# A change to a kernel

A Trainium2 kernel in raw Bass. Each change is traced through the code before it is run; then its result is given, and at the end why.

## The inputs

From the reference program:

~~~python
D_MODEL = 1024
BATCH = 1
SEQ = 1024
DEPTH = 2
DEC_BATCH = 8
DEC_SEQ = 16
PAST_LEN = 1024
CHUNK = 64
N_META = 16
Q_BLOCK = 128
ROPE_THETA = 10000.0
MIX_WIDTH = D_MODEL
MLA_HEADS = 8
MLA_Q_LORA = 256
MLA_KV_LORA = 128
MLA_NOPE = 64
MLA_ROPE = 32
MLA_V = 64
MLA_OUT = MLA_HEADS * MLA_V
SWA_HEADS = 8
SWA_KV_HEADS = 2
SWA_HEAD_DIM = 64
SWA_GROUP = SWA_HEADS // SWA_KV_HEADS
SWA_OUT = SWA_HEADS * SWA_HEAD_DIM
WINDOW = 128
BAND_CHUNKS = WINDOW // CHUNK
D_FF = ((8 * D_MODEL + 3 * 256 - 1) // (3 * 256)) * 256
IN_SPLITS = (MLA_Q_LORA,
             MLA_Q_LORA + MLA_KV_LORA,
             MLA_Q_LORA + MLA_KV_LORA + MLA_ROPE,
             MLA_Q_LORA + MLA_KV_LORA + MLA_ROPE + SWA_OUT,
             MLA_Q_LORA + MLA_KV_LORA + MLA_ROPE + SWA_OUT + SWA_KV_HEADS * SWA_HEAD_DIM)
IN_WIDTH = IN_SPLITS[-1] + SWA_KV_HEADS * SWA_HEAD_DIM
ALPHA = (2.0 * DEPTH) ** 0.25
BETA = (8.0 * DEPTH) ** -0.25
MLA_SCALE = (MLA_NOPE + MLA_ROPE) ** -0.5
~~~

The reference program's inputs, by name, type and shape:

~~~text
x_prompt: float32 [1, 1024, 1024]
x_sample: float32 [8, 16, 1024]
cache_mla_ckv: float32 [2, 8, 1040, 128]
cache_mla_krope: float32 [2, 8, 1040, 32]
cache_swa_k: float32 [2, 8, 144, 2, 64]
cache_swa_v: float32 [2, 8, 144, 2, 64]
meta_tokens: float32 [16, 1024]
in_ln_g: float32 [1024]
in_ln_b: float32 [1024]
w_in: float32 [2, 1024, 1184]
mla_q_norm_g: float32 [2, 256]
mla_w_uq: float32 [2, 256, 8, 96]
mla_kv_norm_g: float32 [2, 128]
mla_w_uk: float32 [2, 128, 8, 64]
mla_w_uv: float32 [2, 128, 8, 64]
swa_sinks: float32 [2, 8]
out_norm_mla_g: float32 [2, 512]
out_norm_swa_g: float32 [2, 512]
w_out: float32 [2, 1024, 1024]
ln1_g: float32 [2, 1024]
ln1_b: float32 [2, 1024]
ffn_w_gate: float32 [2, 1024, 2816]
ffn_w_up: float32 [2, 1024, 2816]
ffn_w_down: float32 [2, 2816, 1024]
ln2_g: float32 [2, 1024]
ln2_b: float32 [2, 1024]
~~~

## The kernel

This version passes the check below. Parts that the changes do not touch are left out, as marked.

~~~python
from contextlib import ExitStack
import numpy as np
import concourse.bass as bass
from concourse import mybir
F32 = mybir.dt.float32
F32R = mybir.dt.float32r
ALU = mybir.AluOpType
ACT = mybir.ActivationFunctionType
AX = mybir.AxisListType
P = 128
L = 2
D = 1024
KD = D // P
SEQ = 1024
NB = 8
NS = 16
META = 16
CH = 64
PAST = 1024
WIN = 128
HEADS = 8
QL = 256
LAT = 128
ROPE = 32
HD = 64
KVH = 2
# ... lines 27 to 31 left out
SAMPLE = SEQ
METAROW = SEQ + NB * NS
# ... lines 34 to 39 left out
CKEYS = META + PAST
WKEYS = META + WIN
# ... lines 42 to 50 left out
MLA_SCALE = (64 + ROPE) ** -0.5
# ... lines 52 to 55 left out
BANK = 512
def rows(t):
    return META if t == TILES - 1 else P
def cols(t):
    return slice(t * P, t * P + rows(t))
def place_of(h):
    return (h % 2) * (HEADS // 2) + h // 2
# ... lines 63 to 69 left out
TAIL = 2 * BANK
# ... lines 71 to 145 left out
        todo, at = merged(j + 1), window[j]
# ... lines 147 to 189 left out
def program(nc, X, LNP, ROT, W_IN, QKVG, W_UQ, W_UK, W_UV, SINKS, MIXG, W_OUT, LN1, W_FF,
# ... lines 191 to 195 left out
    with ExitStack() as ctx:
        names = {}
        def S(name):
            if name not in names:
                names[name] = ctx.enter_context(nc.semaphore(name))
            return names[name]
# ... lines 202 to 204 left out
        class Map:
            def __init__(self, at):
                self.at = at
            def __call__(self, name, shape, dt=F32):
                free = int(np.prod(shape[1:])) * 4
                t = nc.alloc_sbuf_tensor_at(name, shape, dt, offset=self.at)
                self.at += (free + 31) // 32 * 32
                assert self.at <= top, (name, self.at, top)
                return t
        m = Map(start)
        ident = m("ident", [P, P])
# ... lines 216 to 227 left out
        wo_at = (top - 2 * KD * D * 4) // 32 * 32
# ... lines 229 to 235 stand in the diff
        wuq_at = m.at
# ... lines 237 to 243 left out
        KR1 = m("KR1", [P, CKEYS], F32R)
# ... lines 245 to 255 left out
        kv1 = m("kv1", [P, LAT + ROPE])
# ... lines 257 to 259 left out
        rot = [m(f"rot{i}", [P, 192]) for i in range(2)]
# ... lines 261 to 267 stand in the diff
        sqTs = m("sqTs", [P, SWA_H * P], F32R)
        junkA = m("junkA", [P, QL + LAT])
        assert late_a.at <= raw_at + 4 * INW
        m.at = max(m.at, common + 3 * KD * TOK * 4)
        winh = m("winh", [P, KD, INW], F32R)
        winl = m("winl", [P, KD, INW], F32R)
        m = Map(after_kv)
# ... lines 275 to 308 left out
        VB = m("VB", [CH + META, 4, 2, KVH, V66], F32R)
# ... lines 310 to 316 left out
        den = m("den", [P, SWA_H])
# ... lines 318 to 324 stand in the diff
        ol9 = [m(f"ol9{i}", [P, HEADS, META], F32R) for i in range(2)]
# ... lines 326 to 334 left out
        sinkT = m("sinkT", [P, 5])
        nsink = m("nsink", [P, 1])
        assert m.at <= common + 2 * KD * TOK * 4
# ... lines 338 to 365 stand in the diff
        m = Map(pt_at)
        qrest = m("qrest", [P, 4, QT])
        qnh = m("qnh", [P, 4, QT], F32R)
        qnl = m("qnl", [P, 4, QT], F32R)
# ... lines 370 to 376 stand in the diff
        rotB = [m(f"rotB{i}", [rows(8 + i), 2 * ROPE]) for i in range(2)]
        assert m.at <= raw_at + 4 * INW
        m = Map(raw_at + 4 * INW)
        wukl = m("wukl", [P, 4, P], F32R)
        wukh = m("wukh", [P, 4, P], F32R)
        m = Map(common)
# ... lines 383 to 385 left out
        m = Map(wo_at)
        wouth = m("wouth", [P, KD, D], F32R)
        woraw = Map(m.at)("woraw", [P, KD, D])
        woutl = m("woutl", [P, KD, D], F32R)
        m = Map(keys_at)
        mt = m("mt", [P, D])
        hc = m("hc", [P, D])
# ... lines 393 to 400 stand in the diff
        x1 = m("x1", [P, D])
        m.at = dv_at
        mT = [[m(f"mT{i}{a}", [P, KD, P], F32R) for a in "hl"] for i in range(2)]
        mTh, mTl = ([x[a] for x in mT] for a in range(2))
        assert m.at <= wo_at
        m = Map(common)
        m.at = after_x
# ... lines 408 to 419 left out
        PS = ctx.enter_context(nc.psum_tensor("PS", [P, 8 * BANK], F32))
        Sb = [PS[:, 3 * BANK * i:3 * BANK * (i + 1)] for i in range(2)]
        Tb = [PS[:, (6 + i) * BANK:(7 + i) * BANK] for i in range(2)]
        OO = PS[:, 6 * BANK:8 * BANK]
        YB = [PS[:, (2 + 2 * i) * BANK:(4 + 2 * i) * BANK] for i in range(2)]
        block = ctx.enter_context(nc.Block())
        def f(ap):
            return ap.bitcast(F32)
# ... lines 428 to 458 left out
        def load_split(sp, l, which, part=slice(None)):
# ... lines 460 to 489 left out
        def ln_apply(dve, q, x, y, gb, r):
            dve.scalar_tensor_tensor(out=y[0:r, :], in0=x[0:r, :], scalar=mv[q % 2][0:r, 0:1], in1=gb[0:r, 0:D],
                                     op0=ALU.subtract, op1=ALU.mult).then_inc(S("ln_norm"), 1)
            dve.wait_ge(S("ln_root"), q + 1)
            dve.wait_ge(S("ln_norm"), q + 1)
            dve.scalar_tensor_tensor(out=y[0:r, :], in0=y[0:r, :], scalar=rstd[q % 2][0:r, 0:1], in1=gb[0:r, D:2 * D],
                                     op0=ALU.mult, op1=ALU.add).then_inc(S("ln_out"), 1)
# ... lines 497 to 521 left out
        def load_params(sp, l, which):
            for dst, src in small_loads(l, which):
                sp.dma_start(dst, src).then_inc(S("params_in"), 16)
        def params(eng, key):
            eng.wait_ge(S("params_in"), 16 * param_count[key])
# ... lines 527 to 536 left out
        def QN(l, i):
            return 2 * l + i
# ... lines 539 to 581 left out
        def q_rope_at(i):
            return PS[0:rows(8 + i), (4 + i) * BANK:(4 + i) * BANK + HEADS * ROPE]
# ... lines 584 to 587 left out
            return ap[:, :].rearrange("p (k j n) -> p k j n", k=2, n=META)[:, :, 2 * step:2 * step + 2]
        def q_latent_meta_from(step):
# ... lines 590 to 596 stand in the diff
            return ap.rearrange("p h (c n) -> p h c n", c=NB)
        def q_to(flat, t):
            if t == 9:
                return flat[:, 0:P].rearrange("p (h n) -> p h n", n=META)
            return flat[:, :].rearrange("p (c h n) -> p h c n", c=NB, h=HEADS)
# ... lines 602 to 637 left out
        def band_loads(t):
# ... lines 639 to 642 left out
            for c in ([0, 1] if t == 0 else [2] if t == 1 else [2 * t - 1, 2 * t]):
                r0 = CH * (c % 2)
# ... lines 645 to 660 left out
        def _(sp):
# ... lines 662 to 669 left out
            for l in range(L):
# ... lines 671 to 702 left out
                for x, (which, j) in enumerate(PASSES):
                    if which == "W" and j + 2 < 8:
                        sp.wait_ge(S("b_pv"), F(l, "pv", LAST_STEP[x]) + 1)
# ... lines 706 to 717 left out
                def stream_keys(b):
                    i = b % 2
                    sem = S(f"dm_in{i}")
                    if b == 1:
                        sp.wait_ge(S("qa"), 2 * (l + 1))
                        sp.wait_ge(S("qr"), 2 * (l + 1))
# ... lines 724 to 731 stand in the diff
                def stream_values(b):
                    i = b % 2
                    r0 = SAMPLE + NS * b
                    sem = S(f"ds_in{i}")
                    if b >= 2:
                        sp.wait_ge(S("pv"), U(l, b - 2) + 1)
# ... lines 738 to 755 stand in the diff
                stream_values(0)
# ... lines 757 to 766 left out
                sp.dma_start(mixg[:, :], MIXG[l:l + 1, :].to_broadcast([P, D])).then_inc(S("mixg_in"), 16)
# ... lines 768 to 771 left out
                barrier(sp, phase_no(l, "E"))
# ... lines 773 to 817 left out
        def _(pool):
            pool.memset(half[:, :], -0.5).then_inc(S("set"), 1)
            pool.memset(ident[:, :], 0.0).then_inc(S("set"), 1)
# ... lines 821 to 830 left out
            for l in range(L):
# ... lines 832 to 834 left out
                for t in range(TILES):
# ... lines 836 to 840 left out
                    pool.dma_start(KVS[l, cols(t), 0:LAT + ROPE], kv1[0:r, :]).then_inc(S("kv_out"), 16)
# ... lines 842 to 888 left out
                def keys_lo(b):
                    i = b % 2
                    pool.wait_ge(S("dm_hi"), l * NB + b + 1)
                    pool.tensor_tensor(dkl[i][:, :], dkraw[i][:, :], f(dkh[i][:, :]), ALU.subtract)
                    pool.wait_ge(S("dm_lo"), l * NB + b + 1)
                    pool.tensor_tensor(dsh[i][:, :, 1, :], dsraw[i][:, :, :], f(dsh[i][:, :, 0, :]), ALU.subtract)\
                        .then_inc(S("dm_rest"), 1)
# ... lines 896 to 904 stand in the diff
                    r0 = METAROW if n == NB else SAMPLE + NS * n
                    dst = MIX[r0:r0 + NS, 512:1024].rearrange("t (h d) -> h t d", d=HD)
# ... lines 907 to 911 left out
                def mix_root(t):
                    r = rows(t)
                    pool.wait_ge(S("c_mse"), A(l, t) + 1)
                    pool.tensor_tensor(mrs[t % 2][0:r, :], mse[t % 2][0:r, :], half[0:r, 0:1].to_broadcast([r, 2]),
                                       ALU.pow).then_inc(S("c_root"), 1)
                keys_lo(0)
                keys_lo(1)
                w_out_lo(0)
                w_out_lo(1)
                for n in range(UNITS + 2):
                    if 1 <= n <= NB:
                        values_lo(n - 1)
                    if n + 2 < NB:
                        keys_lo(n + 2)
# ... lines 926 to 934 left out
                barrier(pool, phase_no(l, "E"))
# ... lines 936 to 973 left out
        def _(act):
            split_hi(act, 0, "A")
            barrier(act, 1)
            for l in range(L):
# ... lines 978 to 985 left out
                def z_out(t, i):
# ... lines 987 to 993 left out
                    if i == 0:
                        act.activation(junkA[0:r, 0:QL], Sb[0][0:r, 0:QL], ACT.Square, scale=QL ** -0.5,
                                       accum_out=ms[t % 2][0:r, 0:1])
                        ins = act.activation(junkA[0:r, QL:QL + LAT], Sb[0][0:r, QL:QL + LAT], ACT.Square,
                                             scale=LAT ** -0.5, accum_out=ms[t % 2][0:r, 1:2])
                    ins.then_inc(S("a_zs"), 1)
                def stack_hi(t):
# ... lines 1001 to 1009 left out
                    kr = kv1[0:r, LAT:LAT + ROPE].rearrange("p (a d) -> p a d", a=1)
                    if t != 8:
                        act.wait_ge(S("vs_out"), 16 * (9 * l + min(t, 8)))
                        act.activation(vst[0:r, 0, :], zs[0:r, SV0:INW], ACT.Copy)
                        for i in (0, 5):
                            ins = act.activation(krn[0:r, i:i + 3:2, :], kr.to_broadcast([r, 2, ROPE]), ACT.Copy)
                    if is_frames(t):
                        late = lateK[:, 8 - t:16 - t].rearrange("p (a n) -> p a n", a=1)
                        ins = act.activation(krn[:, 1:4:2, 1:9], late.to_broadcast([P, 2, 8]), ACT.Copy)
                        ins.then_inc(S("a_stack_hi"), 1)
                        return
# ... lines 1021 to 1027 stand in the diff
                def post_hi(t):
                    r = rows(t)
                    act.wait_ge(S("a_post1"), A(l, t) + 1)
                    b5 = Sb[1][:, 1024:1536].rearrange("p (k n) -> p k n", n=P)
                    if is_frames(t):
                        act.activation(cqT[:, 0, :, cols(t)], b5[:, 0:2, :], ACT.Copy)
                        act.activation(ckvTh[:, key_cols(t)], b5[:, 2, :], ACT.Copy)
                        act.activation(KR1[:, key_cols(t)], b5[:, 3, :], ACT.Copy).then_inc(S("a_post_hi"), 1)
# ... lines 1036 to 1040 left out
                        act.activation(sqTs[:, 0:512], Tb[1][:, :], ACT.Copy, scale=SWA_SCALE).then_inc(S("a_post_hi2"), 1)
                        return
                    if t == 9:
# ... lines 1044 to 1050 stand in the diff
                def post_sq(t):
                    if is_frames(t):
                        return
                    act.wait_ge(S("a_post2"), AS(l, t) + 1)
                    act.activation(q_to(sqTs, t)[:, 4:8], q_from(Sb[1][:, 1024:1536], t), ACT.Copy, scale=SWA_SCALE)\
# ... lines 1056 to 1081 left out
                def frames_hi(u):
# ... lines 1083 to 1109 left out
                    elif k == "qs":
# ... lines 1111 to 1119 left out
                        act.activation(qrs2[:, :, :, 0:ROPE], x, ACT.Copy, scale=MLA_SCALE).then_inc(S("b_item_hi"), 1)
# ... lines 1121 to 1137 left out
                    elif k == "st":
                        r = i % RINGS
                        act.wait_ge(S("b_st"), q + 1)
                        if i >= RINGS:
                            act.wait_ge(S("b_pv"), F(l, "pv", i - RINGS) + 1)
# ... lines 1143 to 1145 left out
                    elif k == "ox":
                        x = u["x"]
                        act.wait_ge(S("b_pv"), F(l, "pv", u["n"]) + 1)
# ... lines 1149 to 1151 left out
                for u in FRAMES:
                    frames_hi(u)
# ... lines 1154 to 1176 stand in the diff
                        act.activation(streams_of(qlh[0])[:, j:HEADS:4], by_stream(q_latent_pair(j)[:, :, 0:P]), ACT.Copy)
                    act.activation(q_latent_meta(qlh[1], step), q_latent_meta_from(step), ACT.Copy).then_inc(S("qb_hi"), 1)
# ... lines 1179 to 1185 stand in the diff
                    act.wait_ge(S("bias"), U(l, n) + 1)
# ... lines 1187 to 1191 left out
                    act.activation(eed[i][:, 0:1], sinkT[:, 4:5], ACT.Exp, bias=nbs[i][:, 0:1])
                    for g in range(KVH):
# ... lines 1194 to 1202 left out
                def out_hi(n):
                    act.wait_ge(S("pv"), U(l, n) + 1)
# ... lines 1205 to 1208 left out
                def mix_sq(t):
                    r = rows(t)
                    act.wait_ge(S("mt_in"), 16 * (A(l, t) + 1))
                    for i in range(2):
                        ins = act.activation(junkC[0:r, 512 * i:512 * i + 512], mt[0:r, 512 * i:512 * i + 512], ACT.Square,
                                             scale=512 ** -0.5, accum_out=ms[t % 2][0:r, i:i + 1])
                    ins.then_inc(S("c_ms"), 1)
                def mix_hi(t):
# ... lines 1217 to 1219 left out
                        act.wait_ge(S("c_y"), A(l, t - 2) + 1)
# ... lines 1221 to 1234 stand in the diff
                w_out_hi(0)
                q_turned(1)
                w_out_hi(1)
                for n in range(UNITS + 2):
                    if 1 <= n <= NB:
                        values_hi(n - 1)
                    if n + 2 < NB:
                        keys_hi(n + 2)
# ... lines 1243 to 1255 left out
                act.wait_ge(S("oa"), QN(l, 1) + 1)
                act.activation(mixo[1][:, :], YB[1][0:META, 512:1024], ACT.Copy).then_inc(S("oa_out"), 1)
                barrier(act, phase_no(l, "E"))
# ... lines 1259 to 1273 left out
                for k in range(KD):
                    if k < 4:
                        w_hi(act, l, k, k % 3, k, W_ITEMS * l + k)
                    act.activation(acc[:, k, :], f(xh[:, k, :]), ACT.Copy, scale=ALPHA).then_inc(S("f_acc0"), 1)
# ... lines 1278 to 1321 left out
                for t in range(TILES):
# ... lines 1323 to 1327 left out
                    act.activation(xo[t % 2][0:r, :], Sb[t % 2][0:r, 0:1024], ACT.Copy).then_inc(S("d_xo"), 1)
# ... lines 1329 to 1332 left out
        def _(dve):
# ... lines 1334 to 1350 left out
            for l in range(L):
# ... lines 1352 to 1357 left out
                def rotate(out, x, ta, tb, cs, sn, r, n, half_n, sems, items):
# ... lines 1359 to 1364 left out
                    dve.tensor_tensor(tb[:, :, half_n:w], x[:, :, 0:half_n], s2, ALU.mult).then_inc(S(sems[0]), 1)
# ... lines 1366 to 1403 left out
                def stack_lo(t):
                    r = rows(t)
                    dve.wait_ge(S("a_stack_hi"), A(l, t) + 1)
                    kr = kv1[0:r, LAT:LAT + ROPE].rearrange("p (a d) -> p a d", a=1)
                    if t != 8:
                        dve.tensor_tensor(vst[0:r, 1, :], zs[0:r, SV0:INW], f(vst[0:r, 0, :]), ALU.subtract)
                        ins = dve.tensor_tensor(krn[0:r, 4:7:2, :], kr.to_broadcast([r, 2, ROPE]),
                                                f(krn[0:r, 0:1, :]).to_broadcast([r, 2, ROPE]), ALU.subtract)
                    if is_frames(t):
                        ins.then_inc(S("a_stack_lo"), 1)
# ... lines 1414 to 1420 stand in the diff
                       .then_inc(S("a_stack_lo"), 1)
                def post_lo(t):
                    r = rows(t)
                    dve.wait_ge(S("a_post_hi"), A(l, t) + 1)
                    b5 = Sb[1][:, 1024:1536].rearrange("p (k n) -> p k n", n=P)
                    if is_frames(t):
                        dve.tensor_tensor(cqT[:, 1, :, cols(t)], b5[:, 0:2, :], f(cqT[:, 0, :, cols(t)]), ALU.subtract)
                        dve.tensor_tensor(ckvTl[:, key_cols(t)], b5[:, 2, :], f(ckvTh[:, key_cols(t)]), ALU.subtract)
# ... lines 1429 to 1465 left out
                dve.tensor_scalar(nsinkB[:, :], sinkAll[:, 4:P * 5:NS * 5], -1.0, None, ALU.mult).then_inc(S("b_nsink"), 1)
                def frames_lo(u):
# ... lines 1468 to 1490 left out
                    elif k == "qn":
                        s = u["m"] % 2
                        dve.wait_ge(S("b_item_hi"), by_act(l, u))
                        dve.scalar_tensor_tensor(out=QNl[s][:, :], in0=bank_of(u, 0), scalar=MLA_SCALE, in1=f(QNh[s][:, :]),
                                                 op0=ALU.mult, op1=ALU.subtract).then_inc(S("b_item_lo"), 1)
# ... lines 1496 to 1590 left out
                    elif k == "ox":
                        x = u["x"]
                        dve.wait_ge(S("b_pv"), F(l, "pv", u["n"]) + 1)
# ... lines 1594 to 1596 left out
                    elif k == "ot":
# ... lines 1598 to 1620 left out
                        by = rc[x % 2][:, :].rearrange("p (h t d) -> p h t d", h=2, d=1).to_broadcast([P, 2, HALF, HD])
                        dve.tensor_tensor(out, got[:, :, :, 0:HD], by, ALU.mult).then_inc(S("b_item_lo"), 1)
# ... lines 1623 to 1642 stand in the diff
                    dve.wait_ge(S("q_in"), 16 * 6 * (l + 1))
                    x = q_rope_at(i).rearrange("p (h d) -> p h d", d=ROPE)
                    rotate(qr_all[i][:, :, :], x, qra[i][:, :, :], qrb[i][:, :, :], rotB[i][:, 0:ROPE],
                           rotB[i][:, ROPE:2 * ROPE], r, HEADS, ROPE // 2, ("qa_rot", "qa_rope"), q)
                def q_nope_lo(half):
                    a, b = q_nope_halves(half)
                    m = slice(2 * half, 2 * half + 2)
                    dve.wait_ge(S("qa_hi"), QN(l, half) + 1)
                    dve.scalar_tensor_tensor(out=qrest[:, m, :], in0=a, scalar=MLA_SCALE, in1=f(qnh[:, m, :]),
                                             op0=ALU.mult, op1=ALU.subtract).then_inc(S("qa_rest"), 1)
# ... lines 1653 to 1663 stand in the diff
                        dve.tensor_tensor(streams_of(qll[0])[:, j:HEADS:4], by_stream(q_latent_pair(j)[:, :, 0:P]),
                                          streams_of(f(qlh[0][:, :]))[:, j:HEADS:4], ALU.subtract)
                    dve.tensor_tensor(q_latent_meta(qll[1], step), q_latent_meta_from(step),
                                      q_latent_meta(f(qlh[1][:, :]), step), ALU.subtract).then_inc(S("qb_lo"), 1)
                def bias(n):
# ... lines 1669 to 1677 left out
                    dve.wait_ge(S("nsink"), l + 1)
                    dve.wait_ge(S("mx"), q + 1)
                    dve.tensor_tensor(nbs[i][:, 0:1], mx2[i][:, 1:2], nsink[:, 0:1], ALU.min).then_inc(S("bias"), 1)
                def inverse(n):
# ... lines 1682 to 1688 left out
                    dve.tensor_scalar(Pb[i][:, c], Pb[i][:, c], rin[n % 4][:, 0:1], None, ALU.mult).then_inc(S("pnorm"), 1)
# ... lines 1690 to 1709 left out
                def mix_norm(t):
# ... lines 1711 to 1721 left out
                    for i in range(2):
                        ins = dve.scalar_tensor_tensor(out=mn[0:r, 512 * i:512 * i + 512],
# ... lines 1724 to 1726 left out
                                                       op0=ALU.mult, op1=ALU.mult)
                    ins.then_inc(S("c_mixn"), 1)
                def mix_lo(t):
                    r = rows(t)
                    dve.wait_ge(S("c_mh"), A(l, t) + 1)
                    dve.tensor_tensor(mTl[t % 2][:, :, 0:r], heads(Sb[0][:, 0:1024], r), f(mTh[t % 2][:, :, 0:r]),
                                      ALU.subtract).then_inc(S("c_ml"), 1)
                def w_out_lo(k):
                    dve.wait_ge(S("wo_hi"), KD * l + k + 1)
# ... lines 1736 to 1757 stand in the diff
                        bias(n + 1)
# ... lines 1759 to 1769 left out
                dve.wait_ge(S("oa"), QN(l, 0) + 1)
                dve.tensor_copy(mixo[0][:, :], YB[1][:, 0:512]).then_inc(S("oa_out0"), 1)
                barrier(dve, phase_no(l, "E"))
                def residual(t):
# ... lines 1774 to 1781 left out
                    dve.scalar_tensor_tensor(out=x1[0:r, :], in0=hc[0:r, :], scalar=ALPHA, in1=YB[t % 2][0:r, :],
                                             op0=ALU.mult, op1=ALU.add).then_inc(S("c_res"), 1)
# ... lines 1784 to 1805 left out
                for k in range(KD):
# ... lines 1807 to 1811 left out
                    dve.scalar_tensor_tensor(out=acc[:, k, :], in0=f(xl[:, k, :]), scalar=ALPHA, in1=acc[:, k, :],
                                             op0=ALU.mult, op1=ALU.add).then_inc(S("f_acc"), 1)
                def hidden(j, c):
                    for i in range(3):
# ... lines 1816 to 1818 left out
                        dve.tensor_tensor(g, u_bank(i), g, ALU.mult).then_inc(S("f_hid"), 1)
# ... lines 1820 to 1853 left out
        def _(pe):
# ... lines 1855 to 1858 left out
            pe.wait_ge(S("set"), set_no("ident"))
            pe.wait_ge(S("t_zero"), 4)
            barrier(pe, 1)
            for l in range(L):
# ... lines 1863 to 1881 left out
                def post(t):
# ... lines 1883 to 1890 left out
                    for k in range(2):
                        pe.transpose(Sb[1][:, 1024 + k * P:1024 + k * P + r], cqn[0:r, k * P:k * P + P], i)
                    pe.transpose(Sb[1][:, 1280:1280 + r], kv1[0:r, 0:LAT], i)
                    if is_frames(t):
                        pe.transpose(Sb[1][:, 1408:1408 + r], f(krn[0:r, 0:4, :]).rearrange("p a d -> p (a d)"), i)
                        pe.transpose(Tb[0][:, 0:P], f(krn[0:r, 4:8, :]).rearrange("p a d -> p (a d)"), i)
                        pe.transpose(Tb[0][:, P:2 * P], zr[0:r, 8:10, :].rearrange("p a d -> p (a d)"), i)
                        for k in range(4):
# ... lines 1899 to 1905 stand in the diff
                    for k in range(4):
# ... lines 1907 to 1909 left out
                def post_queries(t):
# ... lines 1911 to 1913 left out
                    i = ident[0:r, 0:r]
# ... lines 1915 to 1947 left out
                def frames_pe(u):
# ... lines 1949 to 2001 left out
                    elif k == "mx":
# ... lines 2003 to 2009 left out
                        toks, keys = slice(P * u["tl"], P * u["tl"] + P), slice(u["c0"], u["c1"])
                        both_heads(lambda h: bank_of(u, h)[:, 0:u["c1"] - u["c0"]],
                                   [(lambda r, h: QNh[s][r, toks], lambda r, h: KNh[b][r, keys]),
                                    (lambda r, h: QR1[s][r, toks], lambda r, h: KR1[r, keys])]).then_inc(S("b_item"), 1)
# ... lines 2014 to 2035 left out
                    elif k == "st" and u["which"] == "M":
# ... lines 2037 to 2045 left out
                        keys = slice(*key_range(u["k"]))
                        kk, c0 = step_shape(u)
                        c = slice(c0, BANK)
                        both_heads(lambda h: bank_of(u, h)[0:kk, c],
                                   [(lambda r, h: KNh[b][r, keys], lambda r, h: QNh[s][r, c]),
# ... lines 2051 to 2053 left out
                                    (lambda r, h: KR2[r, keys], lambda r, h: QR2[s][r, c])]).then_inc(S("b_st"), 1)
# ... lines 2055 to 2125 left out
                def q_latent(step):
                    pe.wait_ge(S("qa_lo"), QN(l, step) + 1)
# ... lines 2128 to 2130 left out
                                          (lambda r, h: wukh[r, j, :], lambda r, h: qnl[r, j, :]),
                                          (lambda r, h: wukl[r, j, :], lambda r, h: qnh[r, j, :])])
# ... lines 2133 to 2144 stand in the diff
                    b = n % 2
                    at = P * n if n < NB else 0
                    s = s_of(n)
                    if n < 2:
                        pe.wait_ge(S("qb_lo"), 2 * (l + 1))
                        pe.wait_ge(S("qc_out"), QN(l, 0) + 1)
                        pe.wait_ge(S("qa_rope"), QN(l, n) + 1)
                    else:
                        pe.wait_ge(S("probsT_lo"), G(l, n - 2, groups_of(n - 2)[-1]) + 1)
                    if n == NB:
                        pe.wait_ge(S("qc_out"), QN(l, 1) + 1)
                    if n < NB:
                        pe.wait_ge(S("dm_lo"), l * NB + n + 1)
                        pe.wait_ge(S("dm_rest"), l * NB + n + 1)
                    qh, ql, qr = (x[i][:, at:at + P] for x in (qlh, qll, qrT))
                    def keys(out, kh, kl, kr):
                        pe.matmul(out, qh, kh, start=True, stop=False)
                        pe.matmul(out, qh, kl, start=False, stop=False)
                        pe.matmul(out, ql, kh, start=False, stop=False)
                        return pe.matmul(out, qr, kr, start=False, stop=True)
# ... lines 2165 to 2167 left out
                    for g in range(KVH):
                        c0, o = window_at(g), P
                        if n < NB:
                            for a in range(2):
                                pe.matmul(s[:, c0:c0 + WKEYS], q, dsh[b][:, g, a, :], start=a == 0, stop=a == 1)
                            c0, o = c0 + WKEYS, NS * n
# ... lines 2174 to 2186 stand in the diff
                    for g, blocks in enumerate(turn_blocks(n)):
                        base_ = TAIL if n == NB else BANK * g
                        for b, c0, w in blocks:
                            ins = pe.transpose(s_of(n)[0:w, base_ + P * b:base_ + P * b + P], Pb[n % 2][:, c0:c0 + w],
                                               ident[:, :])
                        ins.then_inc(S("probsT"), 1)
                def values(n):
                    b = n % 2
                    pe.wait_ge(S("probsT_lo"), G(l, n, groups_of(n)[-1]) + 1)
                    if n == 0:
                        pe.wait_ge(S("qc_out"), QN(l, 1) + 1)
# ... lines 2198 to 2201 left out
                    def mla(v, w, at, start, stop):
                        pe.matmul(o, v[0], pt[0:w, :, at:at + P], start=start, stop=False)
                        return pe.matmul(o[:, 0:P], v[1], pt[0:w, 0, at:at + P], start=False, stop=stop)
                    def swa(v, w, at, start, stop):
                        return three(window, pt[0:w, 0, at:at + P], pt[0:w, 1, at:at + P], v[0:w, 0], v[0:w, 1], start, stop)
                    if n == NB:
                        mla((v9[:, 0, :], v9[:, 1, :]), META, TAIL, True, True)
                        swa(vst, META, TAIL + 2 * P, True, True).then_inc(S("pv"), 1)
                        return
                    pe.wait_ge(S("ds_rest"), l * NB + n + 1)
# ... lines 2212 to 2220 stand in the diff
                    out = YB[1][:, 512 * i:512 * (i + 1)]
                    pe.wait_ge(S("out_read"), U(l, NB - 1 + i) + 1)
                    for h in range(HEADS):
                        c = slice(h * HD, h * HD + HD)
                        ins = three(out[0:r, c], hi[:, place_of(h), :], lo[:, place_of(h), :], wuvh[:, c], wuvl[:, c],
# ... lines 2226 to 2273 left out
                barrier(pe, phase_no(l, "E"))
# ... lines 2275 to 2340 left out
def kernel(x_prompt, x_sample, cache_mla_ckv, cache_mla_krope, cache_swa_k, cache_swa_v,
# ... lines 2342 to 2391 left out
    for name, a in arrays.items():
        feed[f"in_{name}"] = C(a)
        args.append(nc.dram_tensor(f"in_{name}", a.shape, F32, kind="ExternalInput").ap())
    for name, shape in outs.items():
        args.append(nc.dram_tensor(f"out_{name}", shape, F32, kind="ExternalOutput").ap())
# ... lines 2397 to 2410 left out
~~~

## The check

Each version is built for the chip and then run in the instruction-level simulator with its race detector on. The run must end, and the outputs must be finite and agree with the reference within bounds. A version can fail by a data race, a semaphore race, a deadlock, NaN or inf, wrong values, a read of memory that it has not written, or a refusal by the build. The simulator fills memory that was never written with NaN and refuses most reads of bytes that still belong to an earlier tile. The race detector takes semaphore waits and drains, with what follows from them, as order. Queue order serves between TensorE's matmuls and transposes, except in the row-tile case below; on another engine it does not order a compute instruction's write after an earlier compute instruction's read, whatever the distance. It also counts as data races, when nothing orders them, two engines on one PSUM bank and 32-partition quadrant, reads included; two matmuls from different row tiles of one tiling mode into one bank and quadrant; and two Pool instructions in which different Q7 cores both read or both write the same 16 partitions, the cores being counted from each operand's start partition. A wait on an engine's compute instruction covers its earlier compute instructions. Most reads of SBUF or PSUM bytes last written under another tensor's name are refused, padding included.

## Change 1, to the kernel above

~~~diff
--- before.py
+++ after.py
@@ -229,7 +229,7 @@
         ckv_at = m.at
         ckvTh = m("ckvTh", [P, TOK], F32R)
         ckvTl = m("ckvTl", [P, TOK], F32R)
-        krT = m("krT", [P, META + P], F32R)
+        krT = m("krT", [ROPE, META + P])
         skT = m("skT", [P, KVH, 2, P + META], F32R)
         v9 = m("v9", [META, 2, P], F32R)
         vst = m("vst", [P, 2, P], F32R)
@@ -261,7 +261,6 @@
         qkvg = m("qkvg", [P, QL + LAT])
         krn = m("krn", [P, 8, ROPE], F32R)
         late_a = Map(raw_at)
-        krs = late_a("krs", [P, 4, ROPE], F32R)
         kss = m("kss", [P, KVH, 2, 2, HD], F32R)
         sqs = late_a("sqs", [P, SWA_H, 2, HD], F32R)
         cqTs = m("cqTs", [P, 2, 2, P], F32R)
@@ -318,7 +317,7 @@
         rc = [m(f"rc{i}", [P, SWA_H]) for i in range(2)]
         qrt = Map(qrt_at)("qrt", [P, HALF, HEADS, ROPE])
         m = Map(after_w)
-        qrT = [m("qrT8", [96, HEADS * P], F32R), m("qrT9", [96, P], F32R)]
+        qrT = [m("qrT8", [ROPE, HEADS * P]), m("qrT9", [ROPE, P])]
         qlh = [m("qlh8", [P, HEADS * P], F32R), m("qlh9", [P, P], F32R)]
         qll = [m("qll8", [P, HEADS * P], F32R), m("qll9", [P, P], F32R)]
         sqT = [m("sqT8", [P, HEADS * P], F32R), m("sqT9", [P, P], F32R)]
@@ -338,28 +337,24 @@
         m = Map(common + 2 * KD * TOK * 4)
         keys_at = m.at
         dkh = [m(f"dkh{i}", [P, CKEYS], F32R) for i in range(2)]
-        drs = [m(f"drs{i}", [P, CKEYS], F32R) for i in range(2)]
         dkraw = [m("dkraw0", [P, CKEYS])]
-        drraw = [m("drraw0", [96, CKEYS])]
+        dkr = [m("dkr0", [ROPE, CKEYS])]
         dsh = [m(f"dsh{i}", [P, KVH, 2, WKEYS], F32R) for i in range(2)]
+        dsraw = [m("dsraw0", [P, KVH, WKEYS])]
+        assert m.at <= keys_at + 24 * 1024
+        m.at = keys_at + 28 * 1024
         pb_at = m.at
         Pb = [m(f"Pb{i}", [P, 1216]) for i in range(2)]
         dv_at = m.at
-        dv = [m(f"dv{i}", [P, 2, 9, P], F32R) for i in range(2)]
-        dt_at = [m.at]
-        dt = [m("dt0", [META + NS, 2, 2, P], F32R)]
-        dsraw = [m("dsraw0", [P, KVH, WKEYS])]
+        dv = [m(f"dv{i}", [P, 2, 11, P], F32R) for i in range(2)]
         assert m.at <= wo_at
         m = Map(wuq_at)
         dkraw.append(m("dkraw1", [P, CKEYS]))
-        drraw.append(m("drraw1", [96, CKEYS]))
-        dt_at.append(m.at)
-        dt.append(m("dt1", [META + NS, 2, 2, P], F32R))
+        dkr.append(m("dkr1", [ROPE, CKEYS]))
         dsraw.append(m("dsraw1", [P, KVH, WKEYS]))
         assert m.at <= wuv_at
-        dvraw = [Map(dv_at + 9216 * i + 4608)(f"dvraw{i}", [P, 9, P]) for i in range(2)]
-        dtraw = [Map(dt_at[i] + 1024)(f"dtraw{i}", [META + NS, 2, P]) for i in range(2)]
-        dkl = [Map(wuq_at if i else keys_at + 4 * 4160)(f"dkl{i}", [P, CKEYS], F32R) for i in range(2)]
+        dvraw = [Map(dv_at + 11264 * i + 5632)(f"dvraw{i}", [P, 11, P]) for i in range(2)]
+        dkl = [Map(wuq_at if i else keys_at + 2 * 4160)(f"dkl{i}", [P, CKEYS], F32R) for i in range(2)]
         olh = Map(ckv_at + 4 * META)("olh", [P, HEADS, P], F32R)
         oll = Map(ckv_at + 4 * TOK + 4 * META)("oll", [P, HEADS, P], F32R)
         mixo = [Map(pb_at)("mixo8", [P, 512]), Map(pb_at + 2048)("mixo9", [META, 512])]
@@ -370,7 +365,6 @@
         qr_all = [m(f"qr_all{i}", [rows(8 + i), HEADS, ROPE]) for i in range(2)]
         qra = [m(f"qra{i}", [rows(8 + i), HEADS, ROPE]) for i in range(2)]
         qrb = [m(f"qrb{i}", [rows(8 + i), HEADS, ROPE]) for i in range(2)]
-        qrs = [m(f"qrs{i}", [rows(8 + i), HEADS, 3, ROPE], F32R) for i in range(2)]
         assert m.at <= pt_at + 4 * 5632
         m = Map(raw_at)
         cq = m("cq", [P, 2, 2, QT], F32R)
@@ -393,8 +387,7 @@
         ln1 = m("ln1", [P, 2 * D])
         mixg = m("mixg", [P, D])
         mn = m("mn", [P, D])
-        assert m.at <= keys_at + 6 * 4160
-        m.at = keys_at + 6 * 4160
+        assert m.at == keys_at + 24 * 1024
         junkC = m("junkC", [P, D])
         m.at = pb_at
         h1 = m("h1", [P, D])
@@ -590,7 +583,7 @@
             two = PS[:, 2 * BANK * step:2 * BANK * (step + 1)].rearrange("p (k n) -> p k n", n=BANK)[:, :, 0:2 * QT]
             return two.rearrange("p k (j n) -> p k j n", n=QT)[:, :, :, P:QT]
         def q_turned_at(i):
-            return OO[0:96, 0:HEADS * rows(8 + i)].rearrange("p (h n) -> p h n", h=HEADS)
+            return OO[0:ROPE, 0:HEADS * rows(8 + i)].rearrange("p (h n) -> p h n", h=HEADS)
         def streams_of(flat):
             return flat[:, :].rearrange("p (c h n) -> p h c n", c=NB, h=HEADS)
         def by_stream(ap):
@@ -724,8 +717,7 @@
                     if b >= 2:
                         sp.wait_ge(S("s_done"), U(l, b - 2) + 1)
                     sp.dma_start(dkraw[i][:, :], CKVT[l, b]).then_inc(sem, 16)
-                    for j in range(3):
-                        sp.dma_start(drraw[i][ROPE * j:ROPE * (j + 1), :], KRT[l, b]).then_inc(sem, 16)
+                    sp.dma_start(dkr[i][:, :], KRT[l, b]).then_inc(sem, 16)
                     for j in range(2):
                         sp.dma_start(dsraw[i][HD * j:HD * (j + 1), :, :],
                                      SKT[l, b].rearrange("(g d) n -> d g n", d=HD)).then_inc(sem, 16)
@@ -738,18 +730,21 @@
                     sp.dma_start(dvraw[i][:, 0:8, :],
                                  CKV[l, b, 0:PAST, :].rearrange("(j p) n -> p j n", p=P)).then_inc(sem, 16)
                     sp.dma_start(dvraw[i][:, 8, :], SV[l, b, 0:P, :]).then_inc(sem, 16)
-                    sp.dma_start(dtraw[i][0:META, 0, :], CKV[l, b, PAST:CKEYS, :]).then_inc(sem, 16)
-                    sp.dma_start(dtraw[i][META:META + NS, 0, :], KVS[l, r0:r0 + NS, 0:LAT]).then_inc(sem, 16)
-                    sp.dma_start(dtraw[i][0:META, 1, :], SV[l, b, P:WKEYS, :]).then_inc(sem, 16)
-                    sp.dma_start(dtraw[i][META:META + NS, 1, :],
+                    sp.dma_start(dvraw[i][META + NS:P, 9:11, :],
+                                 CKV[l, b, 0:P - META - NS, :].rearrange("p (a n) -> p a n", a=1)
+                                 .to_broadcast([P - META - NS, 2, LAT])).then_inc(sem, 16)
+                    sp.dma_start(dvraw[i][0:META, 9, :], CKV[l, b, PAST:CKEYS, :]).then_inc(sem, 16)
+                    sp.dma_start(dvraw[i][META:META + NS, 9, :], KVS[l, r0:r0 + NS, 0:LAT]).then_inc(sem, 16)
+                    sp.dma_start(dvraw[i][0:META, 10, :], SV[l, b, P:WKEYS, :]).then_inc(sem, 16)
+                    sp.dma_start(dvraw[i][META:META + NS, 10, :],
                                  KVS[l, r0:r0 + NS, LAT + ROPE + KVH * HD:KVW]).then_inc(sem, 16)
                 w_out_rows = W_OUT[l].rearrange("(k p) n -> p k n", p=P)
                 def w_out_load(k):
                     sp.dma_start(woraw[:, k, :], w_out_rows[:, k, :]).then_inc(S(f"wo_in{W_OUT_GROUP[k]}"), 16)
+                load_params(sp, l, "E")
                 stream_keys(0)
                 for i in range(2):
                     sp.dma_start(f(sqT[i][:, :]), SQT[8 + i, :, 0:SWA_H * rows(8 + i)]).then_inc(S("sq_in"), 16)
-                load_params(sp, l, "E")
                 w_out_load(0)
                 stream_keys(1)
                 w_out_load(1)
@@ -896,9 +891,7 @@
                 def values_lo(b):
                     i = b % 2
                     pool.wait_ge(S("ds_hi"), l * NB + b + 1)
-                    pool.tensor_tensor(dv[i][:, 1, :, :], dvraw[i][:, :, :], f(dv[i][:, 0, :, :]), ALU.subtract)
-                    pool.wait_ge(S("dt_hi"), l * NB + b + 1)
-                    pool.tensor_tensor(dt[i][:, 1, :, :], dtraw[i][:, :, :], f(dt[i][:, 0, :, :]), ALU.subtract)\
+                    pool.tensor_tensor(dv[i][:, 1, :, :], dvraw[i][:, :, :], f(dv[i][:, 0, :, :]), ALU.subtract)\
                         .then_inc(S("ds_rest"), 1)
                 def store_window(n):
                     pool.wait_ge(S("out_read"), U(l, n) + 1)
@@ -1021,7 +1014,6 @@
                     if t == 9:
                         act.activation(v9[:, 0, :], kv1[0:r, 0:LAT], ACT.Copy)
                     act.wait_ge(S("split_lo"), first[l, "B"] + UK)
-                    act.activation(krs[0:r, 0:2, :], kr.to_broadcast([r, 2, ROPE]), ACT.Copy)
                     for i in range(2):
                         act.activation(kss[0:r, :, 0, i, :], zr[0:r, 8:10, :], ACT.Copy)
                     act.activation(sqs[0:r, :, 0, :], zr[0:r, 0:8, :], ACT.Copy).then_inc(S("a_stack_hi"), 1)
@@ -1044,7 +1036,7 @@
                         act.wait_ge(S("cqT_out"), 16 * (4 * l + 2))
                     act.activation(cqTs[:, 0, :, 0:r], b5[:, 0:2, 0:r], ACT.Copy)
                     act.activation(ckvTh[:, key_cols(t)], b5[:, 2, 0:r], ACT.Copy)
-                    act.activation(krT[:, META:META + P] if t == 8 else krT[:, 0:META], b5[:, 3, 0:r], ACT.Copy)\
+                    act.activation(krT[:, META:META + P] if t == 8 else krT[:, 0:META], b5[0:ROPE, 3, 0:r], ACT.Copy)\
                        .then_inc(S("a_post_hi"), 1)
                     act.wait_ge(S("sqT_out"), 16 * (A(l, t)))
                     act.activation(q_to(sqTs, t)[:, 0:4], q_from(Tb[1], t), ACT.Copy, scale=SWA_SCALE).then_inc(S("a_post_hi2"), 1)
@@ -1154,23 +1146,16 @@
                 barrier(act, phase_no(l, "B"))
                 def keys_hi(b):
                     i = b % 2
-                    act.wait_ge(S(f"dm_in{i}"), 16 * 6 * (l * NB // 2 + b // 2 + 1))
-                    act.activation(dkh[i][:, :], dkraw[i][:, :], ACT.Copy)
-                    act.activation(drs[i][0:96, :], drraw[i][:, :], ACT.Copy).then_inc(S("dm_hi"), 1)
+                    act.wait_ge(S(f"dm_in{i}"), 16 * 4 * (l * NB // 2 + b // 2 + 1))
+                    act.activation(dkh[i][:, :], dkraw[i][:, :], ACT.Copy).then_inc(S("dm_hi"), 1)
                 def values_hi(b):
                     i = b % 2
-                    act.wait_ge(S(f"ds_in{i}"), 16 * 6 * (l * NB // 2 + b // 2 + 1))
+                    act.wait_ge(S(f"ds_in{i}"), 16 * 7 * (l * NB // 2 + b // 2 + 1))
                     act.activation(dv[i][:, 0, :, :], dvraw[i][:, :, :], ACT.Copy).then_inc(S("ds_hi"), 1)
                 def q_nope_hi(half):
                     m = slice(2 * half, 2 * half + 2)
                     act.wait_ge(S("qa"), QN(l, half) + 1)
                     act.activation(qnh[:, m, :], q_nope_halves(half)[0], ACT.Copy, scale=MLA_SCALE).then_inc(S("qa_hi"), 1)
-                def q_rope_hi(i):
-                    r = rows(8 + i)
-                    act.wait_ge(S("qa_rope"), QN(l, i) + 1)
-                    act.activation(qrs[i][:, :, 0:3:2, :],
-                                   qr_all[i][:, :, :].rearrange("p h (a d) -> p h a d", a=1).to_broadcast([r, HEADS, 2, ROPE]),
-                                   ACT.Copy, scale=MLA_SCALE).then_inc(S("qrs_hi"), 1)
                 def q_latent_hi(step):
                     act.wait_ge(S("qb"), QN(l, step) + 1)
                     for j in (2 * step, 2 * step + 1):
@@ -1179,7 +1164,8 @@
                 def q_turned(i):
                     act.wait_ge(S("qc"), QN(l, i) + 1)
                     out = streams_of(qrT[0]) if i == 0 else qrT[1][:, :].rearrange("p (h n) -> p h n", n=META)
-                    act.activation(out, by_stream(q_turned_at(0)) if i == 0 else q_turned_at(1), ACT.Copy)\
+                    act.activation(out, by_stream(q_turned_at(0)) if i == 0 else q_turned_at(1), ACT.Copy,
+                                   scale=MLA_SCALE)\
                        .then_inc(S("qc_out"), 1)
                 def soft(n):
                     i, s = n % 2, s_of(n)
@@ -1221,14 +1207,12 @@
                     act.activation(mTh[t % 2][:, :, 0:r],
                                    Sb[0][:, 0:1024].rearrange("p (k n) -> p k n", n=P)[:, :, 0:r], ACT.Copy)\
                        .then_inc(S("c_mh"), 1)
-                q_rope_hi(0)
                 q_nope_hi(0)
                 q_nope_hi(1)
                 keys_hi(0)
                 q_latent_hi(0)
                 q_turned(0)
                 q_latent_hi(1)
-                q_rope_hi(1)
                 keys_hi(1)
                 params(act, (l, "E"))
                 soft(0)
@@ -1414,7 +1398,6 @@
                         return
                     if t == 9:
                         dve.tensor_tensor(v9[:, 1, :], kv1[0:r, 0:LAT], f(v9[:, 0, :]), ALU.subtract)
-                    dve.tensor_tensor(krs[0:r, 2:4, :], kr.to_broadcast([r, 2, ROPE]), f(krs[0:r, 0:2, :]), ALU.subtract)
                     for i in range(2):
                         dve.tensor_tensor(kss[0:r, :, 1, i, :], zr[0:r, 8:10, :], f(kss[0:r, :, 0, 0, :]), ALU.subtract)
                     dve.tensor_tensor(sqs[0:r, :, 1, :], zr[0:r, 0:8, :], f(sqs[0:r, :, 0, :]), ALU.subtract)\
@@ -1623,20 +1606,10 @@
                 for u in FRAMES:
                     frames_lo(u)
                 barrier(dve, phase_no(l, "B"))
-                params(dve, (l, "E"))
-                dve.tensor_scalar(nsink[:, :], sinkT[:, 4:5], -1.0, None, ALU.mult).then_inc(S("nsink"), 1)
-                def keys_lo(b):
+                def keys_hi(b):
                     i = b % 2
-                    dve.wait_ge(S(f"dm_in{i}"), 16 * 6 * (l * NB // 2 + b // 2 + 1))
-                    dve.tensor_copy(dsh[i][:, :, 0, :], dsraw[i][:, :, :])
-                    dve.wait_ge(S("dm_hi"), l * NB + b + 1)
-                    p = slice(2 * ROPE, 3 * ROPE)
-                    dve.tensor_tensor(drs[i][p, :], drraw[i][p, :], f(drs[i][p, :]), ALU.subtract)\
-                       .then_inc(S("dm_lo"), 1)
-                def values_hi(b):
-                    i = b % 2
-                    dve.wait_ge(S(f"ds_in{i}"), 16 * 6 * (l * NB // 2 + b // 2 + 1))
-                    dve.tensor_copy(dt[i][:, 0, :, :], dtraw[i][:, :, :]).then_inc(S("dt_hi"), 1)
+                    dve.wait_ge(S(f"dm_in{i}"), 16 * 4 * (l * NB // 2 + b // 2 + 1))
+                    dve.tensor_copy(dsh[i][:, :, 0, :], dsraw[i][:, :, :]).then_inc(S("dm_lo"), 1)
                 def q_rotate(i):
                     r, q = rows(8 + i), QN(l, i)
                     dve.wait_ge(S("qr"), q + 1)
@@ -1653,11 +1626,6 @@
                     dve.wait_ge(S("qa_rest"), QN(l, half) + 1)
                     dve.scalar_tensor_tensor(out=qnl[:, m, :], in0=b, scalar=MLA_SCALE, in1=qrest[:, m, :],
                                              op0=ALU.mult, op1=ALU.add).then_inc(S("qa_lo"), 1)
-                def q_rope_lo(i):
-                    dve.wait_ge(S("qrs_hi"), QN(l, i) + 1)
-                    dve.scalar_tensor_tensor(out=qrs[i][:, :, 1, :], in0=qr_all[i][:, :, :], scalar=MLA_SCALE,
-                                             in1=f(qrs[i][:, :, 0, :]), op0=ALU.mult, op1=ALU.subtract)\
-                       .then_inc(S("qrs_lo"), 1)
                 def q_latent_lo(step):
                     dve.wait_ge(S("qb_hi"), QN(l, step) + 1)
                     for j in (2 * step, 2 * step + 1):
@@ -1736,22 +1704,20 @@
                     dve.tensor_tensor(woutl[:, k, :], woraw[:, k, :], f(wouth[:, k, :]), ALU.subtract)\
                         .then_inc(S("wo_rest"), 1)
                 q_rotate(0)
-                q_rope_lo(0)
                 q_nope_lo(0)
                 q_nope_lo(1)
                 q_rotate(1)
-                keys_lo(0)
+                params(dve, (l, "E"))
+                dve.tensor_scalar(nsink[:, :], sinkT[:, 4:5], -1.0, None, ALU.mult).then_inc(S("nsink"), 1)
+                keys_hi(0)
                 q_latent_lo(0)
                 q_latent_lo(1)
                 bias(0)
-                q_rope_lo(1)
-                keys_lo(1)
+                keys_hi(1)
                 inverse(0)
                 for n in range(UNITS + 2):
-                    if 1 <= n <= NB:
-                        values_hi(n - 1)
                     if n + 2 < NB:
-                        keys_lo(n + 2)
+                        keys_hi(n + 2)
                     if n >= 2:
                         out_lo(n - 2)
                     if n + 1 < UNITS:
@@ -1899,7 +1865,7 @@
                             ins = pe.transpose(Tb[1][:, k * P:k * P + P], zr[0:r, 2 * k:2 * k + 2, :].rearrange("p a d -> p (a d)"), i)
                         ins.then_inc(S("a_post1"), 1)
                         return
-                    pe.transpose(Sb[1][:, 1408:1408 + r], f(krs[0:r, :, :]).rearrange("p a d -> p (a d)"), i)
+                    pe.transpose(Sb[1][0:ROPE, 1408:1408 + r], kv1[0:r, LAT:LAT + ROPE], i)
                     for k in range(4):
                         pe.transpose(Tb[0][:, k * P:k * P + r],
                                      f(kss[0:r, k // 2, k % 2, :, :]).rearrange("p a d -> p (a d)"), i)
@@ -2133,12 +2099,11 @@
                     ins.then_inc(S("qb"), 1)
                 def q_turn(i):
                     r = rows(8 + i)
-                    pe.wait_ge(S("qrs_lo"), QN(l, i) + 1)
+                    pe.wait_ge(S("qa_rope"), QN(l, i) + 1)
                     if i == 1:
                         pe.wait_ge(S("qc_out"), QN(l, 0) + 1)
                     for h in range(HEADS):
-                        ins = pe.transpose(q_turned_at(i)[:, place_of(h), :],
-                                           f(qrs[i][:, h, :, :]).rearrange("p a d -> p (a d)"), ident[0:r, 0:r])
+                        ins = pe.transpose(q_turned_at(i)[:, place_of(h), :], qr_all[i][:, h, :], ident[0:r, 0:r])
                     ins.then_inc(S("qc"), 1)
                 def scores(n):
                     i = 0 if n < NB else 1
@@ -2174,13 +2139,13 @@
                         for a in range(2):
                             pe.matmul(s[:, c0:c0 + NS], q, skT[:, g, a, o:o + NS], start=a == 0, stop=a == 1)
                     if n == NB:
-                        ins = keys(s[:, TAIL:TAIL + META], ckvTh[:, 0:META], ckvTl[:, 0:META], krT[0:96, 0:META])
+                        ins = keys(s[:, TAIL:TAIL + META], ckvTh[:, 0:META], ckvTl[:, 0:META], krT[:, 0:META])
                     else:
                         o, o2 = META + SEQ + NS * n, META + NS * n
-                        keys(s[:, TAIL:TAIL + META], dkh[b][:, PAST:CKEYS], dkl[b][:, PAST:CKEYS], drs[b][0:96, PAST:CKEYS])
-                        keys(s[:, TAIL + META:TAIL + META + NS], ckvTh[:, o:o + NS], ckvTl[:, o:o + NS], krT[0:96, o2:o2 + NS])
+                        keys(s[:, TAIL:TAIL + META], dkh[b][:, PAST:CKEYS], dkl[b][:, PAST:CKEYS], dkr[b][:, PAST:CKEYS])
+                        keys(s[:, TAIL + META:TAIL + META + NS], ckvTh[:, o:o + NS], ckvTl[:, o:o + NS], krT[:, o2:o2 + NS])
                         for c in (slice(0, BANK), slice(BANK, 2 * BANK)):
-                            ins = keys(s[:, c], dkh[b][:, c], dkl[b][:, c], drs[b][0:96, c])
+                            ins = keys(s[:, c], dkh[b][:, c], dkl[b][:, c], dkr[b][:, c])
                     ins.then_inc(S("s_done"), 1)
                 def turn_probs(n):
                     pe.wait_ge(S("pnorm"), U(l, n) + 1)
@@ -2212,9 +2177,9 @@
                     w = META + NS
                     for j in range(8):
                         mla((dv[b][:, 0, j, :], dv[b][:, 1, j, :]), P, P * j, j == 0, False)
-                    mla((dt[b][:, 0, 0, :], dt[b][:, 1, 0, :]), w, TAIL, False, True)
+                    mla((dv[b][0:w, 0, 9, :], dv[b][0:w, 1, 9, :]), w, TAIL, False, True)
                     swa(dv[b][:, :, 8, :], P, TAIL + P, True, False)
-                    swa(dt[b][:, :, 1, :], w, TAIL + 2 * P, False, True).then_inc(S("pv"), 1)
+                    swa(dv[b][:, :, 10, :], w, TAIL + 2 * P, False, True).then_inc(S("pv"), 1)
                 def project(i):
                     r = rows(8 + i)
                     hi, lo = (olh, oll) if i == 0 else ol9
~~~

### Trace

1. The diff, in order.
- Maps: `krT` becomes `[ROPE, META + P]` plain F32; `krs` goes, so `sqs` starts at `raw_at`; `qrT8/qrT9` become 32-partition F32.
- Key region: `drs`/`drraw` go, `dkr0/dkr1` come, `dsraw0` moves in, `pb_at` is fixed; `dv` has 11 slots and absorbs `dt`; `dvraw`, `dkl` addresses follow.
- `qrs` goes; the mixing map asserts 24 KiB; `q_turned_at` has 32 partitions.
- SP: one `dkr` load, seven value loads, `load_params(sp, l, "E")` earlier.
- Pool: one values subtraction. ACT and DVE: `krs`, `drs`, `qrs`, `dt` work removed, `keys_hi` on DVE; scale moved to `q_turned`.
- PE: transposes from `kv1` and `qr_all`; rope matmul K=32 in F32; tail from `dv` slots 9, 10.

2. Does everything fit? `krT` keeps 144*4 = 576 bytes per partition and `qrT8` keeps 4096, so later maps do not move. From `keys_at`: `dkh` 8320, `dkraw0` to 12480, `dkr0` to 16640, `dsh` to 21248, `dsraw0` to 22400, under 24576. `pb_at` is 28672, `Pb` adds 9728, so `dv_at` is 38400; `dv` is 2*2*11*128*4/2 = 11264 each, so the end is 60928. Before: 29568 + 9728 + 18432 + 2048 + 1152 = 60928. `assert m.at <= wo_at` sees the same number.

3. Second copy at `wuq_at`: 4160 + 4160 + 1152 = 9472, less than the previous 11520. The mixing map: `mt` 4096, `hc` 4096, `ln1` 8192, `mixg` 4096, `mn` 4096 = 24576, so `assert m.at == keys_at + 24 * 1024` holds. `junkC` then ends at 28672, exactly `pb_at`.

4. In-place aliases. `dkl0` at `keys_at + 2 * 4160` = 8320 is `dkraw0`; `dvraw[i]` at `dv_at + 11264 * i + 5632` is `dv[i][:, 1]`, since 11*128*4 = 5632. Pool reads the raw name and writes the new name over the same elements in one instruction, and PE reads only `dkl` and `dv` afterwards. The names agree.

5. Is every byte of `dvraw` written before `values_hi` copies all 128 partitions and 11 slots? Slots 0:8 and 8 are full. Slots 9 and 10: partitions 32..127 come from the broadcast of `CKV[l, b, 0:96]`, 0..15 and 16..31 from four loads. The destinations are disjoint and only the source repeats, which the Trainium skill's DMA page allows. So no NaN remains in the unused rows, and the matmuls take only `[0:w]` with w = 32.

6. Value semaphores. Seven loads give 112 per block: b = 0 waits 16*7*1, b = 6 waits 16*7*4, layer 1 b = 7 waits 16*7*8; each matches its parity's total. The removed `dt_hi` wait guarded only `dt`; Pool now waits `ds_hi`, PE waits `ds_rest`. Reloading block b waits `pv` of b-2, which follows `ds_rest` and so ACT's `ds_in` wait.

7. Key semaphores. Four loads (dkraw, dkr, two dsraw) match `16 * 4 * (...)`: b=0 waits 64, b=2 waits 128, layer 1 b=0 waits 320. ACT and DVE both wait on `dm_in`. DVE increments `dm_lo` after `dsh` hi; Pool waits `dm_hi` and `dm_lo`, then posts `dm_rest`.

8. Does PE read `dkr` after its DMA, with no compute copy between? `scores` has `pe.wait_ge(S("dm_lo"), l * NB + n + 1)`, and DVE posted that after all four loads' full count. The reload of the buffer waits `s_done` of b-2, posted on the last rope matmul. Removing the DVE wait on `dm_hi` loses nothing: `dsh[:, :, 0]` for b=2 is overwritten only after `dm_in`, itself after `s_done` of 0. This pair is ordered in both directions.

9. `dkr1` lies over `wuq`. `if b == 1` still waits `qa` and `qr` at 2*(l+1), so the projections have finished. Region changes under `mixg` (16384..20480): formerly `drs1`, `dkl0`; now `dkr0`, `dsh0`, `dsh1`. Its waits are left out, but the old occupants were read by the last scores too, and `s_done` of unit 7 covers the new ones alike.

10. The rope query path. `q_turn` lost `qrs_lo` and now waits `qa_rope`, which DVE posts at the end of `rotate` on `qr_all[i]`. The transpose of `[r, 32]` gives `[32, r]`, matching `q_turned_at`; 8*128 columns fill banks 6 and 7, each transpose within one. `q_turned` applies `MLA_SCALE` once, into qrT, where the removed code scaled in `qrs`. No factor is lost or doubled.

11. Does the weaker wait on `q_turn(1)` let it overrun a reader? OO's reader of turn 0 is `q_turned(0)`, covered by `qc_out`. `qr_all` shares `pt_at` with the turned probabilities. The earlier `qrs` sat in the same region with the same PE reader; ACT still runs `q_turned(1)`, which waits `qc`, ahead of the main loop. Those later `pt` writes are not printed.

12. The score matmul: `qr` [32,128] and `kr` [32, up to 512], both F32, after three F32R matmuls with K=128 in the same group. Is K=32 a clashing row tile? Both start at partition 0, in different tiling modes, and the rule names different tiles of one mode. The replaced `mla` tail also ran K=32 onto K=128 partial sums. Both operands share one dtype, and output stays within a bank. The three-term split is replaced by a full fp32 product, so the value is at least as good.

13. `post(t)` now transposes `kv1[0:r, LAT:LAT + ROPE]` to `Sb[1][0:ROPE, 1408:...]`; ACT reads `b5[0:ROPE, 3, 0:r]` to a 32-partition `krT`, shapes [32,128] and [32,16]. Readiness: DVE's removed `krs` line read `kr` after `a_stack_hi`, and the still-present `a_stack_lo` follows that point. PE's entry waits are left out, but the same block already transposed `kv1[0:r, 0:LAT]`.

14. Could tile 9's rotation overwrite the rope columns while PE reads tile 8's? The writing lines are left out. In-order DVE issue reaches a next tile after `post_lo(8)` if tiles run serially, and that waits `a_post_hi`, itself after `a_post1`. The single `kv1` buffer fits this, but the printed lines do not prove it.

15. Deadlock: DVE waits `params` after two rotations, while SP issues these loads before `stream_keys(0)`, which has no wait at b=0. `bias(0)` needs `scores(0)`, which needs `dm_lo(0)` posted earlier by `keys_hi(0)`; block 1 comes after. The own waits of `q_turn(1)` are only `qa_rope` and `qc_out(0)`. No cycle appears.

16. No fault follows from the printed lines. The riskiest new access is PE's direct read of `dkr`, closed by the `dm_lo` wait and the `s_done` wait before reload. Remaining doubt is the `kv1` rope read in step 14, a possible data race. A pass is the forecast.

Verdict before the run: it passes the check (chance of passing: 80 in 100).

### Result

The version passed the check. It also gave the right result on a Trainium2 chip.

## Why change 1 passed

A near version read memory that it had not written, or went out of bounds:

~~~text
RuntimeError: Attempt to read data for sbuf tensor dvraw0_215 (id: 172) accessed memory that's potentially conflicting with
  - dv0_210 (line 210, 
~~~

From that version to this one:

~~~diff
--- before.py
+++ after.py
@@ -728,9 +728,10 @@
                     if b >= 2:
                         sp.wait_ge(S("pv"), U(l, b - 2) + 1)
-                    else:
-                        sp.wait_ge(S("v_zero"), 2 * l + b + 1)
                     sp.dma_start(dvraw[i][:, 0:8, :],
                                  CKV[l, b, 0:PAST, :].rearrange("(j p) n -> p j n", p=P)).then_inc(sem, 16)
                     sp.dma_start(dvraw[i][:, 8, :], SV[l, b, 0:P, :]).then_inc(sem, 16)
+                    sp.dma_start(dvraw[i][META + NS:P, 9:11, :],
+                                 CKV[l, b, 0:P - META - NS, :].rearrange("p (a n) -> p a n", a=1)
+                                 .to_broadcast([P - META - NS, 2, LAT])).then_inc(sem, 16)
                     sp.dma_start(dvraw[i][0:META, 9, :], CKV[l, b, PAST:CKEYS, :]).then_inc(sem, 16)
                     sp.dma_start(dvraw[i][META:META + NS, 9, :], KVS[l, r0:r0 + NS, 0:LAT]).then_inc(sem, 16)
@@ -907,6 +908,4 @@
                     pool.tensor_tensor(mrs[t % 2][0:r, :], mse[t % 2][0:r, :], half[0:r, 0:1].to_broadcast([r, 2]),
                                        ALU.pow).then_inc(S("c_root"), 1)
-                for i in range(2):
-                    pool.memset(dvraw[i][:, 9:11, :], 0.0).then_inc(S("v_zero"), 1)
                 keys_lo(0)
                 keys_lo(1)
@@ -1152,5 +1151,5 @@
                 def values_hi(b):
                     i = b % 2
-                    act.wait_ge(S(f"ds_in{i}"), 16 * 6 * (l * NB // 2 + b // 2 + 1))
+                    act.wait_ge(S(f"ds_in{i}"), 16 * 7 * (l * NB // 2 + b // 2 + 1))
                     act.activation(dv[i][:, 0, :, :], dvraw[i][:, :, :], ACT.Copy).then_inc(S("ds_hi"), 1)
                 def q_nope_hi(half):
~~~

The risky place is the aliased value buffer. `dvraw[i]` lies at `dv_at + 11264 * i + 5632`, which is `dv[i][:, 1]`. In `values_lo`, Pool writes `dv[i][:, 1, :, :]` over it, so all 128 partitions and 11 slots are afterwards last written under the name `dv`. Two blocks later `values_hi` reads `dvraw[i][:, :, :]` whole. The rule stated in the check refuses most reads of bytes last written under another tensor's name, padding included.

Of slots 9 and 10, four loads refill only partitions 0 to 31. The line that keeps the rest right is the load into `dvraw[i][META + NS:P, 9:11, :]`: partitions 32 to 127, both slots, in every call of `stream_values`, with `16 * 7` counting it.

The near version cleared the slots by `pool.memset(dvraw[i][:, 9:11, :], 0.0)`, once per buffer and layer, ahead of `keys_lo(0)`. That serves blocks 0 and 1. At block 2, likely the first failing read, the unused rows of buffer 0 still held Pool's `dv0` bytes. The message agrees: a read of `dvraw0` conflicts with `dv0`. The matmuls take only `[0:w]`, w = 32, so those rows never reach a result; no run of the near version on a chip is shown.

The trace in hindsight. The forecast was right. Step 5 decided it: it asked whether every byte of `dvraw` is written before the whole-buffer copy, and found the broadcast load for partitions 32 to 127. It closed on NaN; the sharper reason is that Pool's `dv` write in step 4 must be undone, under the name `dvraw`, in every block. Neither step ran block 2.

The byte sums (60928 before and after, 24576, 9472) and the counts (112, 64, 128, 320) recount correctly.

Steps 9, 11 and 14 rested on left-out lines. The pass shows no fault in the waits for `mixg`, the later `pt` writes or the `kv1` rope columns.

To carry over. When a raw buffer shares bytes with the tensor computed from it, is read whole and is then overwritten whole under the other name, run the second use of the buffer: every byte read, unused rows included, must be rewritten under the raw name each time round, since a clear done once per layer lasts only until the first overwrite.
